# A change to a kernel

A Trainium2 kernel in raw Bass. Each change is traced through the code before it is run; then its result is given, and at the end why.

## The inputs

From the reference program:

~~~python
D_MODEL = 1024
BATCH = 1
SEQ = 128
DEPTH = 2
DEC_BATCH = 1
DEC_SEQ = 128
PAST_LEN = 128
GRID_W = 64
MIX_W = D_MODEL
NORM_EPS = 1e-6
GLA_HEADS = 4
GLA_DK = 64
GLA_DV = 64
GLA_W = GLA_HEADS * GLA_DV
GLA_GATE_RANK = 16
GLA_TAU = 16.0
GLA_CHUNK = 64
CONV_W = 256
CONV_K = 31
MLA_HEADS = 8
MLA_NOPE = 64
MLA_ROPE = 32
MLA_V = 64
MLA_Q_RANK = 256
MLA_KV_RANK = 128
MLA_W = MLA_HEADS * MLA_V
Q_BLOCK = 128
ROPE_THETA = 10000.0
N_GROUPS = 4
EXPERTS_PER_GROUP = 8
N_EXPERTS = N_GROUPS * EXPERTS_PER_GROUP
TOP_K = 2
EXPERT_FF = 256
IN_SPLIT_SIZES = (GLA_HEADS * GLA_DK, GLA_HEADS * GLA_DK, GLA_W, GLA_W, GLA_GATE_RANK, GLA_GATE_RANK,
                  2 * CONV_W, MLA_Q_RANK, MLA_KV_RANK, MLA_ROPE)
IN_COLS = 1984
kernel_name = "hybrid_gla_conv_mla_hmoe_dit_step"
~~~

The reference program's inputs, by name, type and shape:

~~~text
x_prompt: float32 [1, 128, 1024]
x_sample: float32 [1, 128, 1024]
cache_ckv: float32 [1, 2, 128, 128]
cache_krope: float32 [1, 2, 128, 32]
state_gla_fwd: float32 [1, 2, 4, 64, 64]
state_gla_bwd: float32 [1, 2, 4, 64, 64]
c: float32 [1, 1024]
c_ctx: float32 [1024]
ada_w: float32 [2, 1024, 6144]
ada_b: float32 [2, 6144]
norm1_w: float32 [2, 1024]
norm2_w: float32 [2, 1024]
w_in: float32 [2, 1024, 1984]
gla_wg_f: float32 [2, 16, 256]
gla_bg_f: float32 [2, 256]
gla_wg_b: float32 [2, 16, 256]
gla_bg_b: float32 [2, 256]
gla_norm_w: float32 [2, 256]
conv_w: float32 [2, 31, 256]
conv_b: float32 [2, 256]
conv_ln_w: float32 [2, 256]
conv_ln_b: float32 [2, 256]
mla_qnorm_w: float32 [2, 256]
mla_wuq: float32 [2, 256, 768]
mla_kvnorm_w: float32 [2, 128]
mla_wukv: float32 [2, 128, 1024]
w_out: float32 [2, 1024, 1024]
moe_wg: float32 [2, 1024, 4]
moe_bg: float32 [2, 4]
moe_we: float32 [2, 1024, 32]
moe_be: float32 [2, 32]
moe_w1: float32 [2, 32, 1024, 256]
moe_w3: float32 [2, 32, 1024, 256]
moe_w2: float32 [2, 32, 256, 1024]
final_norm_w: float32 [1024]
~~~

## The kernel

This version passes the check below. Parts that the changes do not touch are left out, as marked.

~~~python
from contextlib import ExitStack
import concourse.bass as bass
import numpy as np
from concourse import mybir
F32 = mybir.dt.float32
F32R = mybir.dt.float32r
BF16 = mybir.dt.bfloat16
U32 = mybir.dt.uint32
ALU = mybir.AluOpType
ACT = mybir.ActivationFunctionType
AX_X = mybir.AxisListType.X
P = 128
# ... lines 13 to 15 left out
NS = 2
N = 128
T = NS * N
EPS = 1e-6
HEADS_G, DK = 4, 64
PAIRS = HEADS_G // 2
RANK = 16
TAU = 16.0
BLK = 32
NB = N // BLK
CLAMP = 80.0
CONV_K, CONV_W = 31, 256
PAD = CONV_K // 2
HEADS_M, NOPE, ROPE, VD = 8, 64, 32, 64
QK = NOPE + ROPE
Q_RANK, KV_RANK = 256, 128
KEYS = 3 * N
NG, EG = 4, 8
NE = NG * EG
FF = 256
GRID_W, THETA = 64, 10000.0
R_ADA, R_N1, R_N2, R_GLA, R_CB, R_CW, R_CLB, R_QN, R_KVN, R_FIN, R_CONV, R_END = 0, 48, 56, 64, 66, 68, 70, 72, 74, 75, 83, 145
# ... lines 38 to 46 stand in the diff
assert L == 2
RING = 6
WOUT_BANKS = (3, 2, 1, 6)
ACT_STEPS, DVE_STEPS, DVE_FIRST = 5, 99, 5
O_UQ, O_UKV, O_CKV, O_S0, O_R, O_RB, O_END = 0, 1536, 2560, 2688, 2944, 3232, 3233
# ... lines 52 to 63 left out
CAP = 32
TOP = 2
NSP = (TOP * T - 1) // CAP
PER_CHUNK = 256 // CAP
# ... lines 68 to 81 left out
CHUNKS = ((MAIN, 0), (SPILL, 0), (MAIN, 1), (MAIN, 2), (SPILL, 1), (MAIN, 3))
# ... lines 83 to 97 left out
def win_at(u):
    return u if u < WIN_UNITS - 1 else WIN_UNITS + 3
# ... lines 100 to 151 left out
    def link(self, instruction):
        self.n += 1
        instruction.then_inc(self.steps.sem, 1)
        self.engine.wait_ge(*self.steps.at(self.layer, self.n))
class Signal:
    def __init__(self, sem, per, first):
        self.sem, self.per, self.first = sem, per, first
    def at(self, layer, k):
        assert not isinstance(k, int) or -self.first <= k <= self.per
        return self.sem, layer * self.per + (self.first + k)
def build(nc, a, o):
    ctx = ExitStack()
    with ctx:
# ... lines 165 to 176 left out
        cst = sb("cst", [P, C_END])
# ... lines 178 to 186 left out
        std = sb("std", [P, T])
# ... lines 188 to 191 left out
        zp = sb("zp", [P, 2, NS, N + 2 * PAD])
        s_out = sb("s_out", [P, 2, PAIRS, P])
        ckr = sb("ckr", [P, N])
        wuq = ops[:, O_UQ:O_UKV].rearrange("p (m n) -> p m n", m=2)
        wukv = ops[:, O_UKV:O_CKV].rearrange("p (h n) -> p h n", h=HEADS_M)
        cckv = ops[:, O_CKV:O_S0]
        s0 = ops[:, O_S0:O_R].rearrange("p (d r v) -> p d r v", d=2, r=PAIRS)
# ... lines 199 to 208 left out
            ada0 = sb("ada0", [P, 8, 8 * 256], F32, before)
        with ExitStack() as mx:
            def ms(name, shape):
                return sb(name, shape, F32, mx)
            Qs = ms("Qs", [QK, HEADS_M, T])
# ... lines 214 to 220 stand in the diff
            rstd_c = ms("rstd_c", [P, 2, T])
            ckvn = ms("ckvn", [P, KEYS])
            kr = ms("kr", [P, KEYS])
# ... lines 224 to 236 stand in the diff
        att = hT[:, :, :].rearrange("p k t -> p (k t)").rearrange("p (d c t) -> p d c t", d=2, t=N)
        cqn = th
        zc = acc[:, :, :, :].rearrange("p m s t -> p m (s t)")
        qd = la[:, :, :].rearrange("p s n -> p (s n)").rearrange("p (d c t) -> p d c t", d=2, t=N)
        kdS = rstd_c[:, :, :].rearrange("p m t -> p (m t)").rearrange("p (c t) -> p c t", t=N)
        def ada_rows(g):
            if g == 0:
                return u1[:, 0, 0:256]
            if g == 5:
                return std[:, :]
            return bS[:, :, :, :].rearrange("p d c t -> p (d c t)")[:, (g % 4) * 256:(g % 4) * 256 + 256]
# ... lines 248 to 282 left out
        B = [ctx.enter_context(nc.psum_tensor(f"bank{i}", [P, 512], F32)) for i in range(8)]
        ident = cst[:, C_ID:C_ID + P]
        ones = cst[:, C_ONE:C_ONE + P]
# ... lines 286 to 293 left out
        par_landed = signal("par_landed", 3 * 16, 3 * 16)
# ... lines 295 to 300 left out
        unit_done = signal("unit_done", units(0))
# ... lines 302 to 323 left out
        winlo_ready = signal("winlo_ready", WIN_UNITS - 1)
        copied = signal("copied", 8)
        COPIED_CKV, COPIED_KR, COPIED_GF, COPIED_Q, COPIED_K, COPIED_CQ, COPIED_V, COPIED_G = range(1, 9)
        csq_ready = signal("csq_ready")
        th_ready = signal("th_ready")
        glu_ready = signal("glu_ready")
        cms_psum = signal("cms_psum")
        cstd_ready = signal("cstd_ready")
        cn_ready = signal("cn_ready")
        ctxT_copied = signal("ctxT_copied", 2)
        q_psum = signal("q_psum", 4)
        qs_ready = signal("qs_ready", 4)
        rot_psum = signal("rot_psum", 3)
        q_roped = signal("q_roped")
        kr_roped = signal("kr_roped")
# ... lines 339 to 358 left out
        dqe_ready = signal("dqe_ready")
        qd_ready = signal("qd_ready")
        dk_ready = signal("dk_ready", 2)
        dke_ready = signal("dke_ready", 2)
        kt_ready = signal("kt_ready", 2)
        qxe_ready = signal("qxe_ready")
        qx_ready = signal("qx_ready")
# ... lines 366 to 380 left out
        gla_ready = signal("gla_ready")
# ... lines 382 to 388 left out
        conv_mixed = signal("conv_mixed", 2)
# ... lines 390 to 434 left out
        def _(sp):
            for i in range(2):
                sp.dma_start(xT[:, 4 * i:4 * i + 4, :], a["xT"][:, 4 * i:4 * i + 4, :]).then_inc(x_landed[i], 16)
            sp.dma_start(cst[:, :], a["consts"]).then_inc(cst_landed, 16)
            for u in range(8):
                sp.dma_start(ada0[:, u, :], ada_block(0, u // 4, u % 4)).then_inc(ada0_landed[u], 16)
            for l in range(L):
                def free(g):
                    if g - RING in COPIED_OUT:
                        sp.wait_ge(*winlo_ready.at(l, COPIED_OUT[g - RING]))
                    elif g >= RING:
                        sp.wait_ge(*unit_done.at(l, g - RING + 1))
                    elif l > 0:
                        w, m = slot_at(g) // 3, slot_at(g) % 3
                        sp.wait_ge(*(down_psum if m == W2 else up_psum).at(l - 1, LAST_IN_SET[w] + 1))
                def input_unit(u):
                    g = win_at(u)
                    free(g)
                    if u == U_CKV:
                        sp.dma_start(ring[:, slot_at(g), 0:KT * CKV_COLS], a["win_ckv"][l]).then_inc(ring_landed[slot_at(g)], 16)
                    else:
                        sp.dma_start(ring[:, slot_at(g), :], a["win"][l, u - 1]).then_inc(ring_landed[slot_at(g)], 16)
                def ada_unit(u):
# ... lines 458 to 460 left out
                    sp.dma_start(ring[:, slot_at(g), :], src).then_inc(ring_landed[slot_at(g)], 16)
                if l == 0:
                    sp.wait_ge(ada0_landed[5], 16)
# ... lines 464 to 470 left out
                for u in range(WOUT_UNITS):
                    g = first_wout(l) + u
                    sp.wait_ge(*unit_done.at(l, g - RING + 1))
                    sp.dma_start(ring[:, slot_at(g), :], a["wout"][l, u]).then_inc(ring_landed[slot_at(g)], 16)
                def expert(i):
                    w, e = tile_set(i), ORDER[i][1]
                    for m in (W1, W3, W2):
                        if i >= SETS:
                            sp.wait_ge(*(down_psum if m == W2 else up_psum).at(l, i - SETS + 1))
                        elif w < 2:
                            last = max(g for g in range(units(l)) if slot_at(g) == 3 * w + m)
                            sp.wait_ge(*unit_done.at(l, last + 1))
                        if m == W2:
                            ins = sp.dma_start(expert_weights(i, m).rearrange("p (m n) -> p m n", m=2),
                                               a["moe_w2"][l, e].rearrange("(m p) n -> p m n", p=P))
                        else:
                            ins = sp.dma_start(expert_weights(i, m), a["moe_w1" if m == W1 else "moe_w3"][l, e].rearrange("(p k) n -> p (k n)", k=KT))
                        ins.then_inc((down_landed if m == W2 else up_landed)[w].sem, 16)
                for u in range(16, 16 + next_units(l) // 4):
                    ada_unit(u)
# ... lines 491 to 497 stand in the diff
                for i in range(2, SETS):
                    expert(i)
                for i in range(SETS, NT):
                    if ORDER[i][0] == MAIN:
                        expert(i)
            for j in range(4):
                sp.wait_ge(head_dve, j + 1)
                sp.dma_start(o["y"][:, 2 * j:2 * j + 2, :], hT[:, 2 * j:2 * j + 2, :]).then_inc(y_stored, 16)
            sp.wait_ge(y_stored, 64)
        @block.gpsimd
        def _(pool):
            pool.memset(gfb[:, :], 1.0).then_inc(init_done, 1)
            pool.memset(zp[:, :, :, :], 0.0).then_inc(init_done, 1)
            pool.memset(epst[:, :], EPS).then_inc(init_done, 1)
            pool.memset(condS[:, :, :], 0.0).then_inc(init_done, 1)
            pool.wait_ge(init_done, 4)
            pool.wait_ge(cst_landed, 16)
            pool.wait_ge(ada0_landed[7], 16)
            for dst, src in operands(0):
                pool.dma_start(dst, src).then_inc(par_landed.sem, 16)
            for l in range(L):
                pool.wait_ge(*kde_ready.at(l, 1))
                pool.tensor_tensor(kd[:, :, :, :], kd[:, :, :, :],
                                   kT[:, 0:1, :, :].broadcast_to([P, 2, PAIRS, N]), ALU.mult).then_inc(kd_ready.sem, 1)
                pool.wait_ge(*kd_ready.at(l, 1))
                pool.wait_ge(*qs_ready.at(l, 4))
                pool.tensor_tensor(rt[NOPE:QK, :, :], Qs[NOPE:QK, :, N:T],
                                   cst[NOPE:QK, C_COS:C_COS + N].unsqueeze(1).broadcast_to([ROPE, HEADS_M, N]),
                                   ALU.mult).then_inc(qcos_ready.sem, 1)
                pool.wait_ge(*qcos_ready.at(l, 1))
                pool.wait_ge(*kr_roped.at(l, 1))
                pool.wait_ge(*ctxT_copied.at(l, 2))
                pool.tensor_copy(Ks[NOPE:QK, :, :], kr[NOPE:QK, :].unsqueeze(1).broadcast_to([ROPE, HEADS_M, KEYS])).then_inc(ks_rope.sem, 1)
                pool.wait_ge(*rows_ready.at(l, 1))
                up_rows = {W1: a["moe_w1"], W3: a["moe_w3"]}
                for q in range(NSP):
# ... lines 534 to 544 left out
                    if q == 0 and l + 1 < L:
                        for dst, src in operands(l + 1):
                            pool.dma_start(dst, src).then_inc(par_landed.sem, 16)
        @block.scalar
        def _(act):
            chain = Chain(act, act_chain)
            def squares(l, first):
                for j in range(4):
                    act.wait_ge(*xs_ready.at(l, first + j))
                    act.activation(xn[:, 2 * j:2 * j + 2, :], xT[:, 2 * j:2 * j + 2, :], ACT.Square).then_inc(sq_ready.sem, 1)
            def first_high(l):
                g = win_at(1)
                ring_wait(act, l, slot_at(g), g // RING + 1)
                act.activation(win_hi[1][:, :], ring[:, slot_at(g), :], ACT.Copy).then_inc(winhi_ready.sem, 1)
# ... lines 559 to 565 left out
            def first_norm(l):
                for j in range(4):
# ... lines 568 to 572 left out
                    act.activation(pair(x_hi, j), pair(hT, j), ACT.Copy).then_inc(xhi_ready.sem, 1)
# ... lines 574 to 578 left out
            def root(l, which, bank):
                act.wait_ge(*ms_ready.at(l, which))
                act.activation(std[:, :], bank[:, 0:T], ACT.Sqrt, scale=1.0 / D, bias=epst[:, 0:1]).then_inc(std_ready.sem, 1)
# ... lines 582 to 586 left out
            for j in range(4):
                act.wait_ge(x_landed[j // 2], 16)
                act.activation(xn[:, 2 * j:2 * j + 2, :], xT[:, 2 * j:2 * j + 2, :], ACT.Square).then_inc(sq_ready.sem, 1)
            root(0, 0, B[4])
            for g in range(2):
                act.wait_ge(head_psum, ADA0_PSUM + g + 1)
                act.activation(xn[:, g, :], B[6 + g][:, 0:256], ACT.Copy).then_inc(head_act, 1)
            for l in range(L):
                chain.start(l)
                def input_hi(u):
                    g = win_at(u)
                    ring_wait(act, l, slot_at(g), g // RING + 1)
                    if u > 2:
# ... lines 600 to 606 stand in the diff
                act.wait_ge(*unit_done.at(l, win_at(U_CKV) + 1))
                act.activation(raw_c[:, 0, :], B[1][:, 0:T], ACT.Copy).then_inc(copied.sem, 1)
# ... lines 609 to 636 stand in the diff
                    for r in range(PAIRS):
                        ins = act.activation(kd[:, d, r, :], bS[:, d, r, :], ACT.Exp, scale=-1.0, bias=bS[:, d, r, last:last + 1])
# ... lines 639 to 653 stand in the diff
                act.wait_ge(*unit_done.at(l, win_at(U_V) + 1))
                act.activation(vS[:, :, :].rearrange("p s n -> p (s n)"), B[0][:, :], ACT.Copy).then_inc(copied.sem, 1)
                modulation(0, B[6])
                act.wait_ge(*unit_done.at(l, win_at(U_G) + 1))
                act.activation(sg[:, :, :].rearrange("p r t -> p (r t)"), B[2][:, :], ACT.Silu).then_inc(copied.sem, 1)
                def gla_transposed(d):
                    for hh in range(2):
                        act.wait_ge(*attT_psum.at(l, 2 * d + hh + 1))
                        act.activation(att[:, d, 4 * hh:4 * hh + 4, :].rearrange("p c t -> p (c t)"), B[2 * hh][:, :], ACT.Copy).then_inc(attT_ready.sem, 1)
                modulation(1, B[5])
                for b, bank in enumerate((3, 4, 6, 7)):
                    act.wait_ge(*q_psum.at(l, b + 1))
                    act.activation(Qs[:, 2 * b:2 * b + 2, :].rearrange("p h t -> p (h t)"), B[bank][0:QK, :], ACT.Copy).then_inc(qs_ready.sem, 1)
                gla_transposed(0)
                modulation(2, B[1])
                gla_transposed(1)
                for kb, bank in enumerate((5, 1, 3)):
                    act.wait_ge(*v_psum.at(l, kb + 1))
                    act.activation(Vs[:, kb, :], B[bank][:, :], ACT.Copy).then_inc(vs_ready.sem, 1)
# ... lines 673 to 683 left out
                act.activation(u1[:, 0, :], B[0][:, :], ACT.Square).then_inc(osq_ready.sem, 1)
                modulation(3, B[2])
                def probabilities_turned(j):
                    act.wait_ge(*prT_psum.at(l, j + 1))
                    act.activation(prT[:, 4 * j:4 * j + 4, :].rearrange("p b t -> p (b t)"), B[(4, 6, 7, 1, 5, 3)[j]][:, :],
                                   ACT.Copy).then_inc(prT_ready.sem, 1)
# ... lines 690 to 692 left out
                act.activation(u1[:, 1, :], B[3][:, :], ACT.Sqrt, scale=1.0 / DK, bias=epst[:, 0:1]).then_inc(ostd_ready.sem, 1)
# ... lines 694 to 696 left out
                act.activation(kdS[:, :, :].rearrange("p c t -> p (c t)"), B[5][:, :], ACT.Copy).then_inc(kdS_ready.sem, 1)
                act.wait_ge(*zc_ready.at(l, 1))
                act.activation(sq_c[:, 0:2, :], zc[:, :, :], ACT.Square).then_inc(zsq_ready.sem, 1)
                for b in range(2):
                    act.wait_ge(*pv_psum.at(l, b + 1))
                    act.activation(mixT[:, 4 + 2 * b:6 + 2 * b, :].rearrange("p k t -> p (k t)"), B[4 + 2 * b][:, :], ACT.Copy).then_inc(mla_ready.sem, 1)
                act.wait_ge(*cvar_psum.at(l, 1))
                act.activation(std[:, :], B[1][:, T:2 * T], ACT.Sqrt, scale=1.0 / CONV_W, bias=epst[:, 0:1]).then_inc(zstd_ready.sem, 1)
                act.wait_ge(*zn_ready.at(l, 1))
                for m in range(2):
                    act.activation(mixT[:, 2 + m, :], zc[:, m, :], ACT.Silu, scale=vecs[:, l, R_CW + m:R_CW + m + 1],
                                   bias=vecs[:, l, R_CLB + m:R_CLB + m + 1]).then_inc(conv_mixed.sem, 1)
                act.wait_ge(*st_psum.at(l, 1))
                act.activation(s_out[:, :, :, :].rearrange("p d r v -> p (d r v)"), B[7][:, :], ACT.Copy).then_inc(st_ready.sem, 1)
                act.wait_ge(*st_ready.at(l, 1))
                for d, name in enumerate(("new_fwd", "new_bwd")):
                    for hh in range(2):
                        act.dma_start(o[name][0, l].rearrange("(r two) k v -> two k r v", two=2)[hh],
                                      s_out[DK * hh:DK * hh + DK, d, :, DK * hh:DK * hh + DK]).then_inc(out_stored.sem, 16)
# ... lines 716 to 775 left out
        def _(pe):
# ... lines 777 to 807 left out
            for l in range(L):
# ... lines 809 to 817 left out
                def input_products(out, u, f, s=None):
                    w_hi, w_lo = (part[u % 2][:, :].rearrange("p (k n) -> p k n", n=256) for part in (win_hi, win_lo))
                    for k in range(KT):
                        for j, (w, x) in enumerate(((w_hi, x_hi), (w_hi, x_lo), (w_lo, x_hi))):
                            if s is None:
                                weights, moving = w[:, k, f * P:f * P + P], x[:, k, :]
                            else:
                                weights, moving = x[:, k, s * N:s * N + N], w[:, k, :]
                            ins = pe.matmul(out, weights, moving, start=(k == 0 and j == 0), stop=(k == KT - 1 and j == 2))
                    return ins
                def input_unit(u, bank):
                    pe.wait_ge(*winlo_ready.at(l, u))
                    for f in range(2):
                        ins = input_products(bank[:, f * T:f * T + T], u, f)
                    ins.then_inc(unit_done.sem, 1)
                def feature_unit(g, bank, x):
                    w = unit(g)
                    project(bank[:, 0:T], w, 0, P, x)
                    project(bank[:, T:2 * T], w, P, P, x).then_inc(unit_done.sem, 1)
                w = slot_of(U_CKV)[:, 0:KT * CKV_COLS].rearrange("p (k n) -> p k n", n=CKV_COLS)
                for k in range(KT):
                    if k % 2 == 0:
                        pe.wait_ge(*h_ready.at(l, k // 2 + 1))
                        pe.wait_ge(*hd_ready.at(l, k // 2 + 1))
                    pe.matmul(B[1][:, 0:T], w[:, k, 0:P], hT[:, k, :], start=(k == 0), stop=(k == KT - 1), skip_group_check=True)
# ... lines 843 to 855 stand in the diff
                        for r in range(PAIRS):
                            c = s * PAIRS + r
# ... lines 858 to 880 stand in the diff
                def modulation_out(g, bank):
                    pe.wait_ge(*ada_copied.at(l, g + 1))
                    ada_transposes(ada_rows(g), bank).then_inc(adaT_psum.sem, 1)
                pe.wait_ge(*copied.at(l, COPIED_Q))
                modulation(0, B[6])
                pe.wait_ge(*b_copied.at(l, 2))
                input_unit(U_G, B[2])
                modulation_out(0, B[6])
                def gla_scores(d):
                    if d == 0:
                        pe.wait_ge(*copied.at(l, COPIED_V))
                        pe.wait_ge(*copied.at(l, COPIED_G))
                    else:
                        pe.wait_ge(*attT_ready.at(l, 2))
                    for c in range(NS * PAIRS):
# ... lines 896 to 908 left out
                pe.wait_ge(*qd_ready.at(l, 1))
                pe.wait_ge(*kt_ready.at(l, 1))
                gla_scores(0)
                pe.wait_ge(*kr_roped.at(l, 1))
                modulation(1, B[5])
                pe.wait_ge(*cn_ready.at(l, 1))
                pe.wait_ge(*glu_ready.at(l, 1))
                pe.wait_ge(*copied.at(l, COPIED_Q))
                pe.wait_ge(*copied.at(l, COPIED_K))
# ... lines 918 to 927 left out
                pe.wait_ge(*ctxT_copied.at(l, 2))
                for b, bank in enumerate((1, 5)):
# ... lines 930 to 932 left out
                    pe.matmul(B[bank][NOPE:QK, :], rot, Qs[NOPE:QK, 4 * b:4 * b + 4, N:T], start=True, stop=True).then_inc(rot_psum.sem, 1)
                pe.wait_ge(*kt_ready.at(l, 2))
# ... lines 935 to 1207 left out
        def _(dve):
# ... lines 1209 to 1215 left out
            def affine(l, which, j):
# ... lines 1217 to 1220 left out
                dve.tensor_scalar(part, part, amp[:, which, k, 1:2], shift[:, k, 1:2], ALU.mult, ALU.add).then_inc(hd_ready.sem, 1)
            def first_low(l):
                dve.wait_ge(*winhi_ready.at(l, 1))
                dve.tensor_tensor(win_lo[1][:, :], ring[:, slot_at(win_at(1)), :], win_hi[1][:, :].bitcast(F32), ALU.subtract).then_inc(winlo_ready.sem, 1)
            def first_norm(l):
                if l > 0:
                    rooted(l, 0, 0)
                for j in range(5):
# ... lines 1229 to 1232 left out
                    if j > 0:
                        dve.wait_ge(*xhi_ready.at(l, j))
                        dve.tensor_tensor(pair(x_lo, j - 1), pair(hT, j - 1), pair(x_hi, j - 1).bitcast(F32), ALU.subtract).then_inc(xlo_ready.sem, 1)
# ... lines 1236 to 1243 left out
            def gated_residual(l, which):
                for k in range(KT):
                    if k % 2 == 0:
                        if which == 0:
                            dve.wait_ge(*unit_done.at(l, first_wout(l) + k // 2 + 1))
# ... lines 1249 to 1265 left out
            def amplitude(l, which, scale, r0):
                link(dve.scalar_tensor_tensor(amp[:, which, :, :], scale, 1.0,
                                              vecs[:, l, r0:r0 + KT].unsqueeze(2).broadcast_to([P, KT, NS]), ALU.add, ALU.mult))
            def first_vectors(l):
                link(dve.tensor_tensor(modA[:, :, :], rawA[:, :, :],
                                       vecs[:, l, R_ADA:R_ADA + 2 * KT].unsqueeze(2).broadcast_to([P, 2 * KT, NS]), ALU.add))
# ... lines 1272 to 1274 left out
            for l in range(L):
                chain.start(l)
                parT = vecs[:, l, :]
                convT = vecs[:, l, R_CONV:R_END]
                def input_lo(u):
# ... lines 1280 to 1286 stand in the diff
                        r0 = R_ADA + (2 + g) * KT
                        dve.tensor_tensor(modB[:, KT * g:KT * g + KT, :].rearrange("p (t c) s -> p t c s", c=2), transposed(bank),
                                          parT[:, r0:r0 + KT].rearrange("p (t c) -> p t c", c=2).unsqueeze(3).broadcast_to([P, 4, 2, NS]),
                                          ALU.add).then_inc(mod_ready.sem, 1)
                    else:
                        dve.tensor_copy(rawA[:, KT * (g - 4):KT * (g - 3), :].rearrange("p (t c) s -> p t c s", c=2),
                                        transposed(bank)).then_inc(mod_ready.sem, 1)
                for s in range(NS):
                    dve.wait_ge(*z_psum.at(l, s + 1))
                    ins = dve.tensor_scalar(la[:, s, :], B[2 * s][:, :], 0.0, None, ALU.min)
                    link(ins)
# ... lines 1298 to 1308 stand in the diff
                    ref = BLK // 2 - 1 + d
                    cum = bS[:, d].rearrange("p c (i t) -> p (c i) t", t=BLK)
                    ins = dve.tensor_tensor(qd[:, d].rearrange("p c (i t) -> p (c i) t", t=BLK), cum,
# ... lines 1312 to 1363 stand in the diff
                            w = convT[:, 2 * k + m:2 * k + m + 1]
                            src = zp[:, m, :, k:k + N]
                            if k == 0:
                                ins = dve.tensor_scalar(acc[:, m, :, :], src, w, None, ALU.mult)
# ... lines 1368 to 1381 stand in the diff
                    ins = dve.tensor_tensor(rt2[NOPE:QK, 4 * b:4 * b + 4, :], B[bank][NOPE:QK, :].rearrange("p (h t) -> p h t", t=N),
                                            sin.unsqueeze(1).broadcast_to([ROPE, 4, N]), ALU.mult)
# ... lines 1384 to 1390 stand in the diff
                    dve.tensor_copy(Ks[0:NOPE, h, :], B[(3, 4, 6, 7)[h % 4]][0:NOPE, 0:KEYS]).then_inc(ks_ready.sem, 1)
# ... lines 1392 to 1398 stand in the diff
                for b, bank in enumerate((7, 1, 5, 3)):
                    dve.wait_ge(*sc_psum.at(l, b + 3))
# ... lines 1401 to 1413 stand in the diff
                modulation(3, B[2])
                dve.wait_ge(*cmean_psum.at(l, 1))
                for m in range(2):
                    ins = dve.scalar_tensor_tensor(zc[:, m, :], B[1][:, 0:T], -1.0 / CONV_W, acc[:, m, :, :].rearrange("p s t -> p (s t)"),
                                                   ALU.mult, ALU.add)
                ins.then_inc(zc_ready.sem, 1)
                dve.wait_ge(*ostd_ready.at(l, 1))
                link(dve.reciprocal(u1[:, 1, :], u1[:, 1, :]))
                for r in range(PAIRS):
                    ins = dve.scalar_tensor_tensor(u1[:, 0, r * T:r * T + T], B[0][:, r * T:r * T + T], parT[:, R_GLA + r:R_GLA + r + 1],
                                                   u1[:, 1, r * T:r * T + T], ALU.mult, ALU.mult)
                link(ins)
                dve.tensor_tensor(mixT[:, 0:2, :].rearrange("p r t -> p (r t)"), u1[:, 0, :], sg[:, :, :].rearrange("p r t -> p (r t)"),
                                  ALU.mult).then_inc(gla_ready.sem, 1)
                dve.wait_ge(*zstd_ready.at(l, 1))
                link(dve.reciprocal(rstd[:, :], std[:, :]))
                dve.tensor_tensor(zc[:, :, :], zc[:, :, :], rstd[:, :].unsqueeze(1).broadcast_to([P, 2, T]), ALU.mult).then_inc(zn_ready.sem, 1)
# ... lines 1431 to 1435 left out
                dve.tensor_scalar(lgT[:, :], B[5][0:NG + NE, 0:T], rbias[:, 0:1], None, ALU.add).then_inc(hd_ready.sem, 1)
# ... lines 1437 to 1452 left out
                dve.tensor_tensor(rv[:, 0, :, 0:NG], g_, rv[:, 3, :, 0:1].broadcast_to([P, NS, NG]), ALU.subtract).then_inc(dif_ready.sem, 1)
# ... lines 1454 to 1458 left out
                dve.tensor_tensor(rv[:, 5], sel, rv[:, 6, :, 0:1].broadcast_to([P, NS, EG]), ALU.subtract).then_inc(dif_ready.sem, 1)
# ... lines 1460 to 1465 left out
                for b in range(4):
                    dve.wait_ge(*tokhi_ready.at(l, b + 1))
                    part_of = (slice(None), b // 2, slice(None), slice(64 * (b % 2), 64 * (b % 2) + 64))
                    dve.tensor_tensor(tok_lo[part_of], B[b][:, :].rearrange("t (p k) -> t k p", k=KT), tok_hi[part_of].bitcast(F32),
                                      ALU.subtract).then_inc(toklo_ready.sem, 1)
# ... lines 1471 to 1476 left out
                def slot_sets(chunk):
                    e0, own = CHUNKS[chunk][1] * PER_CHUNK, Sr[:, chunk % 2, :, :].rearrange("p s (e j) -> p s e j", j=CAP)
# ... lines 1479 to 1512 left out
                def spill_sets(chunk):
# ... lines 1514 to 1517 left out
                    for s in range(NS):
                        own = Sr[:, chunk % 2, s, :]
# ... lines 1520 to 1659 left out
~~~

## The check

Each version is built for the chip and then run in the instruction-level simulator with its race detector on. The run must end, and the outputs must be finite and agree with the reference within bounds. A version can fail by a data race, a semaphore race, a deadlock, NaN or inf, wrong values, a read of memory that it has not written, or a refusal by the build. The simulator fills memory that was never written with NaN and refuses most reads of bytes that still belong to an earlier tile.

## Change 1, to the kernel above

~~~diff
--- before.py
+++ after.py
@@ -38,9 +38,9 @@
 C_ID, C_ONE, C_BLK, C_TF, C_TB, C_MF, C_MB, C_ROT, C_COS, C_SIN, C_T8, C_T4, C_IOTA, C_CUM, C_THR, C_Q, C_ROW, C_SEL, C_SLOT, C_END = (
     0, 128, 256, 384, 512, 640, 768, 896, 928, 1056, 1184, 1248, 1264, 1520, 1584, 1592, 1608, 1616, 1680, 1692)
 W_Q, W_K, W_V, W_G, W_GF, W_A, W_B, W_CQ, W_CKV, W_KR = 0, 256, 512, 768, 1024, 1056, 1312, 1568, 1824, 1952
-WIN = [[(W_CKV, 160), (W_GF, 32)], [(W_Q, 256)], [(W_K, 256)], [(W_CQ, 256)],
-       [(W_A, 256)], [(W_B, 256)], [(W_V, 256)], [(W_G, 256)]]
-U_CKV, U_Q, U_K, U_CQ, U_A, U_B, U_V, U_G = range(8)
+WIN = [[(W_CKV, 160), (W_GF, 32)], [(W_A, 256)], [(W_B, 256)], [(W_Q, 256)],
+       [(W_K, 256)], [(W_CQ, 256)], [(W_V, 256)], [(W_G, 256)]]
+U_CKV, U_A, U_B, U_Q, U_K, U_CQ, U_V, U_G = range(8)
 WIN_UNITS, ADA_UNITS, WOUT_UNITS = 8, 24, 4
 ADA_GROUPS = ADA_UNITS // 4
 CM = 32
@@ -214,7 +214,7 @@
             Vs = ms("Vs", [P, 3, HEADS_M * VD])
             pr = ms("pr", [P, 24, N])
             kp = ms("kp", [P, HEADS_M * KEYS])
-            acc = ms("acc", [P, 2, NS, N])
+            sg = ms("sg", [P, PAIRS, T])
             raw_c = ms("raw_c", [P, 3, T])
             sq_c = ms("sq_c", [P, 3, T])
             th = ms("th", [P, 2, T])
@@ -224,13 +224,13 @@
             qT = ms("qT", [P, NS, PAIRS, N])
             kT = ms("kT", [P, NS, PAIRS, N])
             vS = ms("vS", [P, NS, 256])
-            sg = ms("sg", [P, PAIRS, T])
             la = ms("la", [P, NS, 512])
             u1 = ms("u1", [P, NS, 512])
             bS = ms("bS", [P, 2, NS * PAIRS, N])
             qx = ms("qx", [P, 2, PAIRS, N])
             kd = ms("kd", [P, 2, PAIRS, N])
             kdec = ms("kdec", [P, 2, NS * PAIRS, NB, N])
+            acc = ms("acc", [P, 2, NS, N])
         Ks = kp[0:QK, :].rearrange("p (h n) -> p h n", n=KEYS)
         prT = kp[:, :].rearrange("p (b t) -> p b t", t=N)
         rt, rt2 = (xn[:, 4 * i:4 * i + 4, :].rearrange("p k t -> p (k t)").rearrange("p (h t) -> p h t", t=N) for i in range(2))
@@ -491,7 +491,7 @@
                 sp.wait_ge(*pv_psum.at(l, 2))
                 expert(0)
                 sp.wait_ge(*cvar_psum.at(l, 1))
-                sp.wait_ge(*conv_mixed.at(l, 2))
+                sp.wait_ge(*gla_ready.at(l, 1))
                 expert(1)
                 for u in range(18, 16 + next_units(l)):
                     ada_unit(u)
@@ -600,7 +600,7 @@
                         act.wait_ge(*unit_done.at(l, win_at(u - 2) + 1))
                     act.activation(win_hi[u % 2][:, :], ring[:, slot_at(g), :], ACT.Copy).then_inc(winhi_ready.sem, 1)
                 first_norm(l)
-                input_hi(U_K)
+                input_hi(U_B)
                 def modulation(g, bank):
                     act.wait_ge(*unit_done.at(l, ada_at(4 * g + 3) + 1))
                     act.activation(ada_rows(g), bank[:, 0:256], ACT.Copy).then_inc(ada_copied.sem, 1)
@@ -609,28 +609,16 @@
                 act.activation(kr[NOPE:QK, :].rearrange("p (b n) -> p b n", n=N)[:, 0:3:2, :],
                                B[1][NOPE:QK, T:2 * T].rearrange("p (b n) -> p b n", n=N), ACT.Copy).then_inc(copied.sem, 1)
                 act.activation(gfb[0:2 * RANK, :], B[1][QK:P, T:2 * T], ACT.Copy).then_inc(copied.sem, 1)
-                act.wait_ge(*unit_done.at(l, win_at(U_Q) + 1))
-                act.activation(qT[:, :, :, :].rearrange("p s r t -> p r s t"),
-                               B[6][:, :].rearrange("p (r s t) -> p r s t", r=2, s=2), ACT.Copy, scale=DK ** -0.5).then_inc(copied.sem, 1)
-                input_hi(U_CQ)
                 act.wait_ge(*u_ready.at(l, 1))
                 chain.link(act.activation(u1[:, :, :], u1[:, :, :], ACT.Exp))
                 act.activation(u1[:, :, :], u1[:, :, :], ACT.Ln, bias=1.0).then_inc(sp_ready.sem, 1)
-                act.wait_ge(*unit_done.at(l, win_at(U_K) + 1))
-                act.activation(kT[:, :, :, :].rearrange("p s r t -> p r s t"),
-                               B[7][:, :].rearrange("p (r s t) -> p r s t", r=2, s=2), ACT.Copy).then_inc(copied.sem, 1)
-                input_hi(U_A)
-                act.wait_ge(*unit_done.at(l, win_at(U_CQ) + 1))
-                act.activation(raw_c[:, 1:3, :].rearrange("p m t -> p (m t)"), B[5][:, :], ACT.Copy).then_inc(copied.sem, 1)
-                input_hi(U_B)
+                input_hi(U_Q)
+                act.wait_ge(*unit_done.at(l, win_at(U_B) + 1))
+                act.activation(th[:, :, :].rearrange("p m t -> p (m t)"), B[4][:, :], ACT.Tanh, scale=0.5).then_inc(th_ready.sem, 1)
                 for d in range(2):
                     act.wait_ge(*b_psum.at(l, d + 1))
                     act.activation(bS[:, d, :, :].rearrange("p c t -> p (c t)"), B[2 * d][:, :], ACT.Copy).then_inc(b_copied.sem, 1)
-                act.wait_ge(*copied.at(l, COPIED_CQ))
-                act.activation(sq_c[:, :, :], raw_c[:, :, :], ACT.Square).then_inc(csq_ready.sem, 1)
-                act.wait_ge(*par_landed.at(l, 0))
-                act.activation(ckvn[:, N:2 * N], cckv, ACT.Copy).then_inc(ctxT_copied.sem, 1)
-                act.activation(kr[NOPE:QK, N:2 * N], ckr[NOPE:QK, :], ACT.Copy).then_inc(ctxT_copied.sem, 1)
+                input_hi(U_K)
                 act.wait_ge(*b_copied.at(l, 2))
                 act.activation(qx[:, :, :, :], bS[:, :, PAIRS:2 * PAIRS, :], ACT.Exp).then_inc(qxe_ready.sem, 1)
                 for d, last in ((0, N - 1), (1, 0)):
@@ -639,15 +627,27 @@
                         if (d, r) != (1, PAIRS - 1):
                             chain.link(ins)
                 ins.then_inc(kde_ready.sem, 1)
+                act.wait_ge(*unit_done.at(l, win_at(U_Q) + 1))
+                act.activation(qT[:, :, :, :].rearrange("p s r t -> p r s t"),
+                               B[6][:, :].rearrange("p (r s t) -> p r s t", r=2, s=2), ACT.Copy, scale=DK ** -0.5).then_inc(copied.sem, 1)
+                input_hi(U_CQ)
+                act.wait_ge(*par_landed.at(l, 0))
+                act.activation(ckvn[:, N:2 * N], cckv, ACT.Copy).then_inc(ctxT_copied.sem, 1)
+                act.activation(kr[NOPE:QK, N:2 * N], ckr[NOPE:QK, :], ACT.Copy).then_inc(ctxT_copied.sem, 1)
                 act.wait_ge(*dq_ready.at(l, 1))
                 act.activation(qd[:, :, :, :], qd[:, :, :, :], ACT.Exp).then_inc(dqe_ready.sem, 1)
+                act.wait_ge(*unit_done.at(l, win_at(U_K) + 1))
+                act.activation(kT[:, :, :, :].rearrange("p s r t -> p r s t"),
+                               B[7][:, :].rearrange("p (r s t) -> p r s t", r=2, s=2), ACT.Copy).then_inc(copied.sem, 1)
                 input_hi(U_V)
                 for d in range(2):
                     act.wait_ge(*dk_ready.at(l, d + 1))
                     act.activation(kdec[:, d], kdec[:, d], ACT.Exp).then_inc(dke_ready.sem, 1)
-                act.wait_ge(*unit_done.at(l, win_at(U_B) + 1))
-                act.activation(th[:, :, :].rearrange("p m t -> p (m t)"), B[4][:, :], ACT.Tanh, scale=0.5).then_inc(th_ready.sem, 1)
+                act.wait_ge(*unit_done.at(l, win_at(U_CQ) + 1))
+                act.activation(raw_c[:, 1:3, :].rearrange("p m t -> p (m t)"), B[5][:, :], ACT.Copy).then_inc(copied.sem, 1)
                 input_hi(U_G)
+                act.wait_ge(*copied.at(l, COPIED_CQ))
+                act.activation(sq_c[:, :, :], raw_c[:, :, :], ACT.Square).then_inc(csq_ready.sem, 1)
                 act.wait_ge(*cms_psum.at(l, 1))
                 chain.link(act.activation(sq_c[:, 0, :], B[1][:, 0:T], ACT.Sqrt, scale=1.0 / KV_RANK, bias=epst[:, 0:1]))
                 act.activation(sq_c[:, 1, :], B[1][:, T:2 * T], ACT.Sqrt, scale=1.0 / Q_RANK, bias=epst[:, 0:1]).then_inc(cstd_ready.sem, 1)
@@ -843,13 +843,14 @@
                     ins = pe.matmul(B[1][NOPE:P, T:2 * T], w[:, k, P:CKV_COLS], hT[:, k, :], start=False, stop=(k == KT - 1), skip_group_check=True)
                 ins.then_inc(unit_done.sem, 1)
                 pe.wait_ge(*xlo_ready.at(l, 4))
-                input_unit(U_Q, B[6])
+                pe.wait_ge(*winlo_ready.at(l, U_A))
+                input_products(B[3][:, 0:T], U_A, 0)
                 pe.wait_ge(*par_landed.at(l, 0))
                 pe.wait_ge(*copied.at(l, COPIED_GF))
                 for s in range(NS):
                     pe.matmul(B[2 * s][:, :], gfb[:, s * N:s * N + N], glaw[:, :], start=True, stop=True).then_inc(z_psum.sem, 1)
-                input_unit(U_K, B[7])
-                input_unit(U_CQ, B[5])
+                input_products(B[3][:, T:2 * T], U_A, 1).then_inc(unit_done.sem, 1)
+                input_unit(U_B, B[4])
                 pe.wait_ge(*la_ready.at(l, 1))
                 for d in range(2):
                     for s in range(NS):
@@ -858,23 +859,25 @@
                             ins = pe.matmul(B[2 * d][:, c * N:c * N + N], la[:, s, d * 256 + r * P:d * 256 + r * P + P],
                                             tri[d], start=True, stop=True)
                     ins.then_inc(b_psum.sem, 1)
-                input_unit(U_A, B[3])
+                input_unit(U_Q, B[6])
+                input_unit(U_K, B[7])
+                input_unit(U_CQ, B[5])
                 pe.wait_ge(*ctxT_copied.at(l, 2))
                 pe.wait_ge(*copied.at(l, COPIED_KR))
                 pe.wait_ge(*copied.at(l, COPIED_CQ))
                 rot = cst[NOPE:QK, C_ROT:C_ROT + ROPE]
                 pe.matmul(B[5][NOPE:QK, 2 * N:3 * N], rot, kr[NOPE:QK, 2 * N:3 * N], start=True, stop=True).then_inc(rot_psum.sem, 1)
-                pe.wait_ge(*csq_ready.at(l, 1))
-                pe.wait_ge(*copied.at(l, COPIED_CKV))
-                pe.matmul(B[1][:, 0:T], ones, sq_c[:, 0, :], start=True, stop=True)
-                for m in range(2):
-                    ins = pe.matmul(B[1][:, T:2 * T], ones, sq_c[:, 1 + m, :], start=(m == 0), stop=(m == 1))
-                ins.then_inc(cms_psum.sem, 1)
-                input_unit(U_B, B[4])
                 pe.wait_ge(*winlo_ready.at(l, U_V))
                 pe.wait_ge(*b_copied.at(l, 1))
                 for s in range(NS):
                     ins = input_products(B[0][:, s * T:s * T + T], U_V, None, s)
+                    if s == 0:
+                        pe.wait_ge(*csq_ready.at(l, 1))
+                        pe.wait_ge(*copied.at(l, COPIED_CKV))
+                        pe.matmul(B[1][:, 0:T], ones, sq_c[:, 0, :], start=True, stop=True)
+                        for m in range(2):
+                            ins = pe.matmul(B[1][:, T:2 * T], ones, sq_c[:, 1 + m, :], start=(m == 0), stop=(m == 1))
+                        ins.then_inc(cms_psum.sem, 1)
                 ins.then_inc(unit_done.sem, 1)
                 def modulation(g, bank):
                     four_units(lambda u: slot_of(ada_at(4 * g + u)), bank, unit_done.sem)
@@ -1280,7 +1283,7 @@
                     dve.wait_ge(*winhi_ready.at(l, u))
                     dve.tensor_tensor(win_lo[u % 2][:, :], ring[:, slot_at(win_at(u)), :], win_hi[u % 2][:, :].bitcast(F32), ALU.subtract).then_inc(winlo_ready.sem, 1)
                 first_norm(l)
-                input_lo(U_K)
+                input_lo(U_B)
                 def modulation(g, bank):
                     dve.wait_ge(*adaT_psum.at(l, g + 1))
                     if g < 4:
@@ -1298,11 +1301,15 @@
                 for s in range(NS):
                     ins = dve.scalar_tensor_tensor(u1[:, s, :], la[:, s, :], 2.0, B[2 * s][:, :], ALU.mult, ALU.subtract)
                 ins.then_inc(u_ready.sem, 1)
-                input_lo(U_CQ)
                 dve.wait_ge(*sp_ready.at(l, 1))
                 dve.tensor_tensor(la[:, :, :], la[:, :, :], u1[:, :, :], ALU.subtract).then_inc(la_ready.sem, 1)
-                input_lo(U_A)
-                input_lo(U_B)
+                input_lo(U_Q)
+                dve.wait_ge(*unit_done.at(l, win_at(U_A) + 1))
+                dve.wait_ge(*th_ready.at(l, 1))
+                dve.scalar_tensor_tensor(zp[:, 0, :, PAD:PAD + N], th[:, 0, :].rearrange("p (s t) -> p s t", s=2), 1.0,
+                                         B[3][:, 0:T].rearrange("p (s t) -> p s t", s=2), ALU.add, ALU.mult)
+                dve.scalar_tensor_tensor(zp[:, 1, :, PAD:PAD + N], th[:, 1, :].rearrange("p (s t) -> p s t", s=2), 1.0,
+                                         B[3][:, T:2 * T].rearrange("p (s t) -> p s t", s=2), ALU.add, ALU.mult).then_inc(glu_ready.sem, 1)
                 dve.wait_ge(*b_copied.at(l, 2))
                 C = NS * PAIRS
                 for d in range(2):
@@ -1312,52 +1319,6 @@
                                             cum[:, :, ref:ref + 1].broadcast_to([P, C * NB, BLK]), ALU.subtract)
                 link(ins)
                 dve.tensor_scalar(qd[:, :, :, :], qd[:, :, :, :], CLAMP, None, ALU.min).then_inc(dq_ready.sem, 1)
-                for d in range(2):
-                    ref = BLK // 2 - 1 + d
-                    cum = bS[:, d].rearrange("p c (i t) -> p c i t", t=BLK)
-                    link(dve.tensor_tensor(kdec[:, d], cum[:, :, :, ref:ref + 1].broadcast_to([P, C, NB, N]),
-                                           bS[:, d].unsqueeze(2).broadcast_to([P, C, NB, N]), ALU.subtract))
-                    dve.tensor_scalar(kdec[:, d], kdec[:, d], CLAMP, None, ALU.min).then_inc(dk_ready.sem, 1)
-                    if d == 0:
-                        input_lo(U_V)
-                dve.wait_ge(*copied.at(l, COPIED_Q))
-                dve.wait_ge(*qxe_ready.at(l, 1))
-                dve.tensor_tensor(qx[:, :, :, :], qx[:, :, :, :], qT[:, 1:2, :, :].broadcast_to([P, 2, PAIRS, N]), ALU.mult).then_inc(qx_ready.sem, 1)
-                dve.wait_ge(*dqe_ready.at(l, 1))
-                qflat = qT[:, :, :, :].rearrange("p s r t -> p (s r t)")
-                dve.tensor_tensor(qd[:, :, :, :].rearrange("p d c t -> p d (c t)"), qd[:, :, :, :].rearrange("p d c t -> p d (c t)"),
-                                  qflat.unsqueeze(1).broadcast_to([P, 2, C * N]), ALU.mult).then_inc(qd_ready.sem, 1)
-                dve.wait_ge(*copied.at(l, COPIED_K))
-                kflat = kT[:, :, :, :].rearrange("p s r t -> p (s r) t")
-                def decayed_keys(d):
-                    dve.wait_ge(*dke_ready.at(l, d + 1))
-                    dve.tensor_tensor(kdec[:, d], kdec[:, d], kflat.unsqueeze(2).broadcast_to([P, C, NB, N]), ALU.mult).then_inc(kt_ready.sem, 1)
-                decayed_keys(0)
-                input_lo(U_G)
-                dve.wait_ge(*rot_psum.at(l, 1))
-                cos, sin = cst[NOPE:QK, C_COS:C_COS + N], cst[NOPE:QK, C_SIN:C_SIN + N]
-                own = kr[NOPE:QK, 2 * N:3 * N]
-                link(dve.tensor_tensor(std[NOPE:QK, 0:N], B[5][NOPE:QK, 2 * N:3 * N], sin, ALU.mult))
-                link(dve.tensor_tensor(own, own, cos, ALU.mult))
-                dve.tensor_tensor(own, own, std[NOPE:QK, 0:N], ALU.add).then_inc(kr_roped.sem, 1)
-                dve.wait_ge(*unit_done.at(l, win_at(U_A) + 1))
-                dve.wait_ge(*th_ready.at(l, 1))
-                dve.scalar_tensor_tensor(zp[:, 0, :, PAD:PAD + N], th[:, 0, :].rearrange("p (s t) -> p s t", s=2), 1.0,
-                                         B[3][:, 0:T].rearrange("p (s t) -> p s t", s=2), ALU.add, ALU.mult)
-                dve.scalar_tensor_tensor(zp[:, 1, :, PAD:PAD + N], th[:, 1, :].rearrange("p (s t) -> p s t", s=2), 1.0,
-                                         B[3][:, T:2 * T].rearrange("p (s t) -> p s t", s=2), ALU.add, ALU.mult).then_inc(glu_ready.sem, 1)
-                dve.wait_ge(*cstd_ready.at(l, 1))
-                link(dve.reciprocal(rstd_c[:, :, :], sq_c[:, 0:2, :]))
-                w = parT[:, R_KVN:R_KVN + 1]
-                dve.scalar_tensor_tensor(ckvn[:, 0:N], raw_c[:, 0, 0:N], w, rstd_c[:, 0, 0:N], ALU.mult, ALU.mult)
-                dve.scalar_tensor_tensor(ckvn[:, 2 * N:3 * N], raw_c[:, 0, N:T], w, rstd_c[:, 0, N:T], ALU.mult, ALU.mult)
-                dve.wait_ge(*glu_ready.at(l, 1))
-                for m in range(2):
-                    ins = dve.scalar_tensor_tensor(cqn[:, m, :], raw_c[:, 1 + m, :], parT[:, R_QN + m:R_QN + m + 1],
-                                                   rstd_c[:, 1, :], ALU.mult, ALU.mult)
-                ins.then_inc(cn_ready.sem, 1)
-                decayed_keys(1)
-                modulation(0, B[6])
                 def taps(k0, k1):
                     for k in range(k0, k1):
                         for m in range(2):
@@ -1368,14 +1329,59 @@
                             else:
                                 ins = dve.scalar_tensor_tensor(acc[:, m, :, :], src, w, acc[:, m, :, :], ALU.mult, ALU.add)
                         link(ins)
+                def key_decays(d):
+                    ref = BLK // 2 - 1 + d
+                    cum = bS[:, d].rearrange("p c (i t) -> p c i t", t=BLK)
+                    link(dve.tensor_tensor(kdec[:, d], cum[:, :, :, ref:ref + 1].broadcast_to([P, C, NB, N]),
+                                           bS[:, d].unsqueeze(2).broadcast_to([P, C, NB, N]), ALU.subtract))
+                    dve.tensor_scalar(kdec[:, d], kdec[:, d], CLAMP, None, ALU.min).then_inc(dk_ready.sem, 1)
+                kflat = kT[:, :, :, :].rearrange("p s r t -> p (s r) t")
+                def decayed_keys(d):
+                    dve.wait_ge(*dke_ready.at(l, d + 1))
+                    dve.tensor_tensor(kdec[:, d], kdec[:, d], kflat.unsqueeze(2).broadcast_to([P, C, NB, N]), ALU.mult).then_inc(kt_ready.sem, 1)
+                input_lo(U_K)
+                key_decays(0)
+                input_lo(U_CQ)
+                key_decays(1)
+                input_lo(U_V)
+                dve.wait_ge(*copied.at(l, COPIED_Q))
+                dve.wait_ge(*qxe_ready.at(l, 1))
+                dve.tensor_tensor(qx[:, :, :, :], qx[:, :, :, :], qT[:, 1:2, :, :].broadcast_to([P, 2, PAIRS, N]), ALU.mult).then_inc(qx_ready.sem, 1)
+                dve.wait_ge(*dqe_ready.at(l, 1))
+                qflat = qT[:, :, :, :].rearrange("p s r t -> p (s r t)")
+                dve.tensor_tensor(qd[:, :, :, :].rearrange("p d c t -> p d (c t)"), qd[:, :, :, :].rearrange("p d c t -> p d (c t)"),
+                                  qflat.unsqueeze(1).broadcast_to([P, 2, C * N]), ALU.mult).then_inc(qd_ready.sem, 1)
+                dve.wait_ge(*copied.at(l, COPIED_K))
+                decayed_keys(0)
+                dve.wait_ge(*glu_ready.at(l, 1))
+                taps(0, 1)
+                input_lo(U_G)
+                decayed_keys(1)
+                dve.wait_ge(*rot_psum.at(l, 1))
+                cos, sin = cst[NOPE:QK, C_COS:C_COS + N], cst[NOPE:QK, C_SIN:C_SIN + N]
+                own = kr[NOPE:QK, 2 * N:3 * N]
+                link(dve.tensor_tensor(std[NOPE:QK, 0:N], B[5][NOPE:QK, 2 * N:3 * N], sin, ALU.mult))
+                link(dve.tensor_tensor(own, own, cos, ALU.mult))
+                dve.tensor_tensor(own, own, std[NOPE:QK, 0:N], ALU.add).then_inc(kr_roped.sem, 1)
+                dve.wait_ge(*cstd_ready.at(l, 1))
+                link(dve.reciprocal(rstd_c[:, :, :], sq_c[:, 0:2, :]))
+                w = parT[:, R_KVN:R_KVN + 1]
+                dve.scalar_tensor_tensor(ckvn[:, 0:N], raw_c[:, 0, 0:N], w, rstd_c[:, 0, 0:N], ALU.mult, ALU.mult)
+                dve.scalar_tensor_tensor(ckvn[:, 2 * N:3 * N], raw_c[:, 0, N:T], w, rstd_c[:, 0, N:T], ALU.mult, ALU.mult)
+                for m in range(2):
+                    ins = dve.scalar_tensor_tensor(cqn[:, m, :], raw_c[:, 1 + m, :], parT[:, R_QN + m:R_QN + m + 1],
+                                                   rstd_c[:, 1, :], ALU.mult, ALU.mult)
+                ins.then_inc(cn_ready.sem, 1)
+                taps(1, 4)
+                modulation(0, B[6])
                 def masked(d):
                     for hh in range(2):
                         dve.wait_ge(*att_psum.at(l, 2 * d + hh + 1))
                         dve.tensor_tensor(att[:, d, 4 * hh:4 * hh + 4, :], B[2 * hh][:, :].rearrange("p (h t) -> p h t", t=N),
                                           mask[1 - d].unsqueeze(1).broadcast_to([P, 4, N]), ALU.mult).then_inc(att_ready.sem, 1)
-                taps(0, 3)
+                taps(4, 6)
                 masked(0)
-                taps(3, 12)
+                taps(6, 13)
                 modulation(1, B[5])
                 for b, bank in enumerate((1, 5)):
                     dve.wait_ge(*rot_psum.at(l, 2 + b))
@@ -1384,7 +1390,7 @@
                 link(ins)
                 dve.wait_ge(*qcos_ready.at(l, 1))
                 dve.tensor_tensor(Qs[NOPE:QK, :, N:T], rt[NOPE:QK, :, :], rt2[NOPE:QK, :, :], ALU.add).then_inc(q_roped.sem, 1)
-                taps(12, 16)
+                taps(13, 16)
                 masked(1)
                 for h in range(HEADS_M):
                     dve.wait_ge(*k_psum.at(l, h + 1))
@@ -1392,7 +1398,7 @@
                 modulation(2, B[1])
                 dve.wait_ge(*mod_ready.at(l, 3))
                 amplitude(l, 1, modB[:, 2 * KT:3 * KT, :], R_N2)
-                taps(16, 21)
+                taps(16, 23)
                 for b, bank in enumerate((4, 6)):
                     dve.wait_ge(*sc_psum.at(l, b + 1))
                     dve.tensor_reduce(mx_s[:, 4 * b:4 * b + 4], B[bank][:, :].rearrange("p (h t) -> p h t", t=N), AX_X, ALU.max)
@@ -1401,13 +1407,13 @@
                     ins = dve.tensor_reduce(mx_s[:, 8 + 2 * b:10 + 2 * b], B[bank][:, :].rearrange("p (h t) -> p h t", t=T), AX_X, ALU.max)
                 link(ins)
                 dve.tensor_scalar(mx_s[:, 16:32], mx_s[:, 0:16], -float(QK) ** -0.5, None, ALU.mult).then_inc(nmax_ready.sem, 1)
-                taps(21, 28)
+                taps(23, 30)
                 dve.wait_ge(*exp_done.at(l, 16))
                 link(dve.reciprocal(mx_s[:, 48:64], mx_s[:, 32:48]))
                 dve.tensor_tensor(pr[:, 0:8, :], pr[:, 0:8, :], mx_s[:, 48:56].unsqueeze(2).broadcast_to([P, 8, N]), ALU.mult).then_inc(pr_ready.sem, 1)
                 dve.tensor_tensor(pr[:, 8:24, :].rearrange("p (h b) t -> p h (b t)", b=2), pr[:, 8:24, :].rearrange("p (h b) t -> p h (b t)", b=2),
                                   mx_s[:, 56:64].unsqueeze(2).broadcast_to([P, 8, T]), ALU.mult).then_inc(pr_ready.sem, 1)
-                taps(28, CONV_K)
+                taps(30, CONV_K)
                 for m in range(2):
                     ins = dve.tensor_scalar(acc[:, m, :, :], acc[:, m, :, :], 0.5, parT[:, R_CB + m:R_CB + m + 1], ALU.mult, ALU.add)
                 ins.then_inc(conv_ready.sem, 1)
~~~

### Trace

1. The hunks, in order.
 - `WIN`/`U_*`: the order becomes CKV 0, A 1, B 2, Q 3, K 4, CQ 5, V 6, G 7.
 - Buffers: `sg` moves to `acc`'s old place in the `mx` stack, and `acc` moves to its end.
 - SP: the wait before `expert(1)` changes from `conv_mixed` 2 to `gla_ready` 1.
 - ACT: `input_hi` order; the `th` copy from B[4] moves early; the `qT`, `kT`, `raw_c`, `sq_c` and `ckvn` copies move late; the `qx`/`kd` exponentials stay and thereby come before the `qT` and `kT` copies.
 - PE: A's halves go around the z products (B[3]); B (B[4]) precedes the cumulative products; Q, K, CQ follow; the `cms_psum` products (B[1]) go between V's halves (B[0]).
 - DVE: GLU moves early, `key_decays` becomes a function, `input_lo` calls move, the taps are resplit.

2. Unit counts. `win_at(u)` is u up to 6, and 11 for G. PE increments `unit_done` in the order CKV 1, A 2, B 3, Q 4, K 5, CQ 6, V 7, four ada units to 11, G 12. A's increment sits on its second half only, so one increment per unit holds. `winhi_ready` on ACT runs 1 (A, by `first_high`), 2 B, 3 Q, 4 K, 5 CQ, 6 V, 7 G, and DVE calls `input_lo` in the same order. `win_hi[u % 2]` is rewritten for Q (u=3) only after `unit_done` of unit 1, and for G (u=7) only after unit 5. The counts agree.

3. `copied` must still run CKV, KR, GF, Q, K, CQ, V, G. The new ACT order is B[1] three times, `qT`, `kT`, `raw_c`, `vS`, `sg`: 1 to 8 as named.

4. Chain counts. Do the links still number 5 on ACT and 99 on DVE? ACT: one for `u1`, three for `kd`, one for the square root, giving 5. DVE taps split as 0-1, 1-4, 4-6, 6-13, 13-16, 16-23, 23-30, 30-31: 31 links in all, as before. Two `key_decays` links, two in the rotation and one reciprocal are kept. The totals do not move.

5. Memory moves. Both tiles are 2048 bytes per partition. From the start of `mx`: Qs 8192, Vs 14336, pr 26624, kp 38912; the next 2048 bytes were `acc` and become `sg`; then raw_c, sq_c and th end at 49152. That is exactly two expert sets of 24576, so the second set plausibly ends there, though the definition of `expert_weights` is left out. Under that placement the SP wait must cover the last read of `sg`, which is the product carrying `gla_ready`. `cvar_psum` covers `sq_c`. The new wait fits the new layout. `acc`, at the end, is read until `conv_mixed`; what overlays it later is left out.

6. PSUM. B[3] and B[4] are now written soon after `xlo_ready` 4. In layer 0 their printed earlier reader, the square root on B[4], precedes the norm that PE has waited for. A's second half has its own `start`, which by the Trainium skill's PSUM page clears bits of the bank, not data; the first half is already complete, so nothing is lost. The same holds for V's halves in B[0]. The B[1] products wait for `csq_ready` and for `copied`, whose counts 1 to 3 cover all three readers. After the loop `ins` is V's second half, so `unit_done` is placed correctly. PE waits for `glu_ready` before the query products, which covers B[3] and B[4].

7. Is there a cycle? DVE GLU waits for `th_ready`, ACT waits for B's products, and these need `winlo_ready` 2, issued before z. The Q split needs A done, which needs `xlo_ready` 4, A's own splits and the z inputs. K's split needs ACT past `b_psum`, which PE issues before Q. CQ's split needs Q done. V's split needs K done. G's split needs CQ done and `dk_ready` 2, and both key decays precede it on DVE. `rot_psum` needs `raw_c`, copied after both `dke_ready`. `cms_psum` needs `csq_ready`, after G's high split, and the waits there on PE's work are for products that PE issues before it. No cycle appears.

8. `th`/`cqn` alias. The `glu_ready` wait directly before `cqn` is removed. DVE now waits for it before `taps(0, 1)`, earlier in the same stream, so the write of `cqn` still follows the GLU reads. `zp` was cleared by GpSimd; `pool.wait_ge(init_done, 4)` precedes the parameter DMAs, PE waits for those before z, and DVE waits for z. Closed. `qd` over `la` still waits for `b_copied` 2.

9. Readers of the moved copies. `qT` is read by DVE after `copied` Q. `kT` is read by `decayed_keys` after `copied` K; the function is defined earlier, but its first call stands after that wait. PE rotation waits for `ctxT_copied` 2 and CQ. A further reader of `kT` is on GpSimd, in text the diff leaves alone:
 `pool.wait_ge(*kde_ready.at(l, 1))`
 `pool.tensor_tensor(kd[...], kd[...], kT[:, 0:1, :, :].broadcast_to(...), ALU.mult)`.
 Who orders the write of `kT` before it? In the old ACT stream, the `kT` copy came before the `kd` exponentials, and `kde_ready` rode on the last of those.

10. In the new ACT stream, `ins.then_inc(kde_ready.sem, 1)` stands directly before the `qT` copy; then come `input_hi(U_CQ)`, the context copies, `dq_ready`, the `qd` exponential, `unit_done` of K, and only then `act.activation(kT...)`. So `kde_ready` 1 no longer implies `kT`. For layer 0 the earlier GpSimd waits are `init_done` 4, `cst_landed` and `ada0_landed[7]`; none follows the `kT` copy. GpSimd never waits for `copied` K before this product.

11. Does some chain hold the ACT write behind the GpSimd read instead? Before the copy ACT waits, besides CQ's ring load, for Q done, `par_landed`, `dq_ready` and K done. None depends on `kd_ready`: the first is PE work, the second is issued by GpSimd before its layer loop, the third is DVE work. So read and write of `kT[:, 0]` are unordered in both directions. The Trainium skill's overview says engines are parallel and synchronise only through semaphores, and calls unsynced access to one memory a real hazard.

12. Timing makes the early read likely: at `kde_ready`, K's products, a Q copy and further ACT work still lie ahead. In layer 0 `kT` then holds earlier bytes or none at all, depending on where `ada0` lies, which is left out. Wrong `kd` would spoil the new states too, but the unordered pair exists on every schedule.

13. Weighing. Counts, banks, chain totals and the buffer moves hold on the printed lines. The fault is the GpSimd product reading `kT` with only `kde_ready` as its guard, after that signal moved ahead of the ACT copy. It is certain on every schedule, so the race detector is expected to stop the run on it; NaN or an unwritten read is the lesser alternative. The forecast is a data race on `kT` between ACT and GpSimd.

Verdict before the run: it fails with a data race (chance of passing: 4 in 100).

### Result

The version read memory that it had not written, or went out of bounds.

~~~text
RuntimeError: Attempt to read data for sbuf tensor kT (id: 50) accessed memory that's potentially conflicting with
  - ada0 (line 166, 
~~~

## Trying a fix

Steps 9 to 11 found this fault. The message names `kT` (id 50) as the tensor read; `ada0` and line 166 belong to the conflicting earlier tile. Its text is cut after that. GpSimd needs the `COPIED_K` count beside `kde_ready`; a wait there keeps the new ACT order.

~~~diff
--- before.py
+++ after.py
@@ -518,4 +518,5 @@
             for l in range(L):
                 pool.wait_ge(*kde_ready.at(l, 1))
+                pool.wait_ge(*copied.at(l, COPIED_K))
                 pool.tensor_tensor(kd[:, :, :, :], kd[:, :, :, :],
                                    kT[:, 0:1, :, :].broadcast_to([P, 2, PAIRS, N]), ALU.mult).then_inc(kd_ready.sem, 1)
~~~

The fifth `copied` increment rides on the `kT` copy, so the GpSimd product now follows both that write and the `kd` exponentials. Nothing ACT waits for before the copy comes from this product, so no cycle arises, and no count or space total moves. The remaining risk is a second fault hidden by the first, chiefly in what overlays the moved `acc` or in the left-out ring rules. Chance of passing: 85 in 100.

The patched version passed the check.

The pass confirms that the wait for `COPIED_K` cures the fault and that no second one hides behind it in this check; the patched version was not run on a chip. It orders only what the data requires: GpSimd gives up a start before the `kT` copy, which was never usable, and the change keeps its new order. The pass rests on both layers together and tests no other hunk alone.

## Why change 1 failed

An increment on a compute instruction of one engine covers, for a consumer elsewhere, that engine's compute up to it and what its earlier waits had already ordered, but not its later compute. Before the change the `kT` copy stood ahead of the `kd` exponentials on ACT, so `kde_ready` covered it too. The check's rule on an earlier tile's bytes decides the message; the missing order comes from the code.

A run on a chip could go wrong too: by the Trainium skill's overview engines meet only through semaphores, so `kd` could be formed from stale bytes.

The trace in hindsight. Steps 9 to 12 reached the pair, but step 13 chose the wrong class. It assumed without checking that the race detector would speak first and called an unwritten read the lesser alternative.

Step 12 already held the contrary facts. K's products and further ACT work still lay ahead of the write, so the read was likely to come first. In layer 0 no earlier write of `kT` exists, so any such early read meets either unwritten bytes or another tile's. Where `ada0` lies, which step 12 left open, only chooses between those two; neither is reported as a data race.

Step 11 is loose twice. It says of `par_landed` "the second is issued by GpSimd before its layer loop", which holds for layer 0 only: layer 1's operands are issued inside layer 0's loop, after that layer's `kd` product. It also lists four waits and sorts three; the fourth, K done, is PE work. So "None depends on `kd_ready`" is too wide: in layer 1 the `par_landed` wait follows layer 0's `kd` product. It does not follow layer 1's own, so the conclusion stands.

To carry over. When a copy moves behind an increment on its engine, look for consumers on other engines that relied on that increment to cover the copy. If the tile has no earlier write and the consumer runs first in the simulator, expect the read of unwritten or foreign bytes to be reported.
